# A change to a kernel

A Trainium2 kernel in raw Bass. Each change is traced through the code before it is run; then its result is given, and at the end why.

## The inputs

From the reference program:

~~~python
D_MODEL = 1024
BATCH = 1
SEQ = 256
DEPTH = 2
DEC_BATCH = 8
DEC_SEQ = 8
PAST_LEN = 256
PAGE_SIZE = 128
N_EVEN = (DEPTH + 1) // 2
N_ODD = DEPTH // 2
H_A = 4
DK_A = 128
DV_A = 128
CONV_A = 4
CHUNK_A = 64
QKV_A = H_A * (2 * DK_A + DV_A)
D_B = 512
CONV_B = 3
IN_EVEN = QKV_A + H_A * DV_A + 2 * H_A + 3 * D_B
CAT_EVEN = H_A * DV_A + D_B
H_C = 16
HD_C = 64
BRANCHES = ((128, 1), (512, 4), (2048, 16))
WINDOW_MAX = 2048
BAND_BLK = 128
N_GROUPS = 4
E_PER_GROUP = 8
TOP_K_IN_GROUP = 2
D_EXPERT = 256
EPS = 1e-6
kernel_name = 'hybrid_deltanet_shortconv_dilatedattn_hmoe_step'
~~~

The reference program's inputs, by name, type and shape:

~~~text
x_prompt: float32 [1, 256, 1024]
x_sample: float32 [8, 8, 1024]
state_a_ssm: float32 [1, 8, 4, 128, 128]
state_a_conv: float32 [1, 8, 3, 1536]
state_b_conv: float32 [1, 8, 2, 512]
cache_c_k: float32 [1, 8, 256, 16, 64]
cache_c_v: float32 [1, 8, 256, 16, 64]
c_prompt: float32 [1, 1024]
c_sample: float32 [8, 1024]
w_ada: float32 [2, 1024, 6144]
b_ada: float32 [2, 6144]
norm1: float32 [2, 1024]
norm2: float32 [2, 1024]
norm_f: float32 [1024]
w_in_even: float32 [1, 1024, 3592]
conv_a_w: float32 [1, 4, 1536]
a_log: float32 [1, 4]
dt_bias: float32 [1, 4]
o_gain_a: float32 [1, 128]
conv_b_w: float32 [1, 3, 512]
w_out_even: float32 [1, 1024, 1024]
w_qkv_odd: float32 [1, 1024, 3072]
w_out_odd: float32 [1, 1024, 1024]
w_router_group: float32 [2, 1024, 4]
b_router_group: float32 [2, 4]
w_router_expert: float32 [2, 1024, 32]
b_router_expert: float32 [2, 32]
w_exp_gate: float32 [2, 4, 8, 1024, 256]
w_exp_up: float32 [2, 4, 8, 1024, 256]
w_exp_down: float32 [2, 4, 8, 256, 1024]
~~~

## The kernel

This version passes the check below. Parts that the changes do not touch are left out, as marked.

~~~python
from contextlib import ExitStack
import numpy as np
import concourse.bass as bass
from concourse import mybir
F32 = mybir.dt.float32
F32R = mybir.dt.float32r
I32 = mybir.dt.int32
ALU = mybir.AluOpType
ACT = mybir.ActivationFunctionType
AX = mybir.AxisListType
P = 128
D = 1024
C = D // P
NP_, NS, NB = 256, 64, 8
LS = NS // NB
T = NP_ + NS
TT = [(0, 128), (128, 128), (256, 64)]
NCOND = 1 + NB
# ... lines 19 to 28 left out
SLOTS = 64
# ... lines 30 to 34 left out
PAIRS, QUADS = NG * NE // 2, NG * NE // 4
QS = 4 * SLOTS
# ... lines 37 to 47 left out
    same = (j // LS == i // LS)[:, :NS]
# ... lines 49 to 75 left out
def trunk_program(nc, I, O):
    at, n = {}, 0
    for k, v in constants().items():
        at[k] = (n, n + v.shape[1])
# ... lines 80 to 86 left out
    with ExitStack() as ctx:
        def sb(name, shape, dt=F32):
            return ctx.enter_context(nc.sbuf_tensor(name, shape, dt))
        def sem(name):
            return ctx.enter_context(nc.semaphore(name))
# ... lines 92 to 94 left out
        with nc.sbuf_tensor("hT", [P, C, T], F32) as hT, nc.sbuf_tensor("scratch", [P, C, T], F32) as scratch:
            pass
        with nc.sbuf_tensor("farA", [P, 2, 2, D], F32) as farA:
# ... lines 98 to 101 left out
        mod = sb("mod", [P, 2, 6, C, NCOND])
# ... lines 103 to 111 left out
        combine = [nc.dram_tensor(f"combine{l}", (2 * T, D), F32) for l in range(2)]
        tiny = sb("tiny", [P, 512])
        ARENA = 28080
        with nc.sbuf_tensor("arena", [P, ARENA], F32) as arena:
            pass
        BEFORE_PARTS = 11648
        with ExitStack() as split_parts:
            def part(name, shape, dt=F32R):
# ... lines 120 to 125 left out
        permT = sb("permT", [P, 2, T], F32R)
        with nc.sbuf_tensor("farB", [P, 2, D], F32) as farB:
            pass
        ysB = sb("ysB", [P, 2, D], F32R)
        HG_AT = 5 * D + 6 * QS + 2 * T + 2 * D
        MID_ROW_AT = HG_AT + 2 * C * QS
        sb("above_moe", [P, ARENA - HG_AT])
        def K(name, rows=P):
            a, b = at[name]
            return const[0:rows, a:b]
# ... lines 136 to 228 left out
        EXTRA_AT = [19008, 23104, 14912]
# ... lines 230 to 237 left out
        def ysplit(k):
            return ysA[:, k % 3, :, :] if k % 3 < 2 else ysB[:, :, :]
        def far_rows(k):
            return farA[:, k % 3, 0, :] if k % 3 < 2 else farB[:, 0, :]
        banks = ctx.enter_context(nc.psum_tensor("bank", [P, NBANK * 512], F32))
        bank = [banks[:, 512 * i:512 * i + 512] for i in range(NBANK)]
# ... lines 244 to 537 left out
                tiles(("row", *MID_PAIRS[0]), 1)
# ... lines 539 to 544 left out
                tiles(("row", *MID_PAIRS[1]), 1)
# ... lines 546 to 557 left out
        bank_full = [sem(f"bank_full{i}") for i in range(NBANK)]
# ... lines 559 to 581 left out
        slot_of, load_no, before = {}, {}, {}
# ... lines 583 to 604 left out
        unit_loaded = [sem(f"unit_loaded{i}") for i in range(R + 6)]
# ... lines 606 to 637 left out
        ld_const, ld_rowsM, ld_rows = sem("ld_const"), sem("ld_rowsM"), sem("ld_rows")
        ld_x, ld_small, ld_router1 = sem("ld_x"), sem("ld_small"), sem("ld_router1")
        ld_states, ld_amask = sem("ld_states"), sem("ld_amask")
        sent = sem("sent")
        ktok_sent = sem("ktok_sent")
        NROWSM, NROWS, NSMALL = 6, 4, 8
        half_used = sem("half_used")
        vstep, astep, pstep = sem("vstep"), sem("astep"), sem("pstep")
        y_sent = sem("y_sent")
        dve_results, act_results, pool_results = sem("dve_results"), sem("act_results"), sem("pool_results")
# ... lines 648 to 701 left out
        def result(who, name, ins):
            s, order = ORDER[who]
            assert order[name] == made[who], (who, name, order[name], made[who])
# ... lines 705 to 718 left out
        for pair in MID_PAIRS:
            reads(("row", *pair), ("act", ("row", *pair)))
            reads(("turn", *pair), ("dve", ("mod", *pair)))
# ... lines 722 to 731 left out
        PASS = ("perm", "gathered", "even", "odd", "slot_gate", "gate_taken", "gate_up", "silu", "hid", "turned", "hidT",
                "down", "y_hi", "y_lo", "turned_perm", "permT", "spread", "tmp", "added", "squared", "paired", "summed", "scaled", "y_turned")
        moe = {k: sem(f"moe_{k}") for k in PASS}
        more = [{k: sem(f"more{l}_{k}") for k in PASS + ("next",) + tuple(f"twin{i}" for i in range(NX))} for l in range(2)]
# ... lines 736 to 742 stand in the diff
            for u in range(24):
                unit_tile[ada_unit(l, u)] = tile_of["row", l, u // 2 * 2]
            for b in range(NB):
                unit_tile[cache_unit("K", b)] = tile_of["K", b, 1]
# ... lines 747 to 753 left out
        def wait_slot(sp, n):
            l = 1 if n >= unit_of["moe1"] else 0
            if slot_of[n] >= R and n >= unit_of["moe0"] and (before[n] is None or before[n] < unit_of["moe1"] <= n) \
                    and (l == 0 or slot_of[n] // 2 != 4):
                if l == 0:
                    after(sp, "dve", ("s", 1))
                    if slot_of[n] // 2 == NX - 1:
                        full(sp, out_tile(0, C - 1))
                else:
                    after(sp, "dve", ("sout", NB - 1))
                    after(sp, "act", ("aout", NB - 1))
# ... lines 765 to 767 left out
            for l, name in enumerate(("in", "qkv")):
                if 0 <= n - unit_of[name] < SPLIT_UNITS[l]:
                    after(sp, "dve", ("lo", l, 2 * (n - unit_of[name]) + 1))
                    return
            if n in unit_tile:
                full(sp, unit_tile[n])
# ... lines 774 to 776 left out
            sp.wait_ge(moe["gate_up" if j < 2 else "down"], PAIRS * l + k + 1)
# ... lines 778 to 782 left out
        def ada_half(n):
            l, u = divmod(n, 24)
            half, a = u % 2, 256 * (u - u % 2)
            return I["w_ada"][l].rearrange("(c p) n -> p c n", p=P)[:, NCG * half:NCG * half + NCG, a:a + 512]
# ... lines 787 to 802 left out
        def load_router(eng, l, s):
            for dst, src in ((wr[l][:, :, 0:4], I["w_router_group"][l].rearrange("(c p) n -> p c n", p=P)),
                             (wr[l][:, :, 4:36], I["w_router_expert"][l].rearrange("(c p) n -> p c n", p=P)),
                             (br[l][:, 0:4], I["b_router_group"][l:l + 1].to_broadcast([P, 4])),
                             (br[l][:, 4:36], I["b_router_expert"][l:l + 1].to_broadcast([P, 32]))):
# ... lines 808 to 821 stand in the diff
            AUX_ORDER += [("spread", q - 1, m) for m in range(C) if q] + [("perm", 2 * q), ("perm", 2 * q + 1)]
        AUX_ORDER += [("spread", QUADS - 1, m) for m in range(C)]
        def aux_bank(*at):
            return bank[AUX_BANKS[AUX_ORDER.index(at) % len(AUX_BANKS)]]
# ... lines 826 to 834 left out
        def _(sp):
            def load(n, src, width=256):
                wait_slot(sp, n)
                sp.dma_start(slot(n, width), src).then_inc(unit_loaded[slot_of[n]], 16)
            def load_experts(l, first, end):
                base = unit_of[f"moe{l}"]
                for x in range(first, end):
                    k, j = USER[x]
                    for w, (view, e) in enumerate(expert_parts(k)[2 * j:2 * j + 2]):
                        n = base + 2 * x + w
                        wait_slot(sp, n)
                        sp.dma_start(place_of(n), view[NG * NE * l + e])\
                          .then_inc(unit_loaded[slot_of[n]], 16)
            def load_more(l):
                after(sp, "dve", f"flag{l}")
                S = more[l]
                def load_pair(k):
                    for j, (view, e) in enumerate(expert_parts(k)):
                        sp.dma_start(spare_twin(l, k, j // 2)[:, j % 2, :], view[NG * NE * l + e])\
                          .then_inc(S[f"twin{(3 * k + j // 2) % NX}"], 16)
                v = sp.value_load(flag[:, :], min_val=0, max_val=1)
                with sp.If(v >= 1):
                    sp.wait_ge(moe["down"], PAIRS * (l + 1))
                    for k in range(PAIRS):
                        if k >= 2:
                            sp.wait_ge(S["down"], k - 1)
                        load_pair(k)
                    with sp.Fori(1, PASSES - 1) as i:
                        for k in range(PAIRS):
                            sp.wait_ge(S["down"], PAIRS * i + (k - 1))
                            load_pair(k)
                    sp.wait_ge(S["down"], PAIRS * (PASSES - 1))
            for dst, src in ((rowsM0[0:2], I["norm1"]), (rowsM0[2:4], I["norm2"]),
                             (rowsM0[4:5], I["norm_f"].rearrange("(a d) -> a d", a=1)),
                             (rowsM0[5:17], I["b_ada"].rearrange("l (j d) -> (l j) d", d=D)),
                             (rowsM0[17:18], I["c_prompt"]), (rowsM0[18:26], I["c_sample"])):
                sp.dma_start(dst, src).then_inc(ld_rowsM, 16)
            for l in range(2):
                if l == 0:
# ... lines 874 to 881 left out
                        load(unit_of["out0"] + u, wide(I["w_out_even"][0], 256 * u))
                    load_experts(0, 0, 2)
                    for m, a in MID_PAIRS:
# ... lines 885 to 890 stand in the diff
                        load(cache_unit("K", b), I["cache_c_k"][0, b].rearrange("(p a) h d -> p a (h d)", a=2), D)
                        for u in (HEAD_UNITS + 2 * b, HEAD_UNITS + 2 * b + 1):
                            load(ada_unit(1, u), ada_half(24 + u), 512)
                        load(cache_unit("V", b), I["cache_c_v"][0, b].rearrange("(p a) h d -> p a (h d)", a=2), D)
# ... lines 895 to 898 left out
            for i in (1, 3, 5):
                after(sp, "dve", ("yt", i))
                n = TT[i // 2][1]
                sp.dma_start(y_out(i), ytok[0:n, i // 2, 512:1024]).then_inc(y_sent, 16)
            sp.wait_ge(y_sent, 16 * 6)
        @block.gpsimd
        def _(pool):
            pool_steps = [0]
            def link(ins):
                pool_steps[0] += 1
                ins.then_inc(pstep, 1)
                pool.wait_ge(pstep, pool_steps[0])
            def norm_samples(tag):
                l, j = int(tag[0]), 0 if tag[1] == "1" else 3
                hs, xs = [x[:, :, NP_:T].rearrange("p c (b t) -> p c b t", b=NB) for x in (hT, xT)]
                of_token = rstd[:, NP_:T].rearrange("p (b t) -> p b t", b=NB).unsqueeze(1).to_broadcast([P, C, NB, LS])
                of_row = gainA[:, :, 1:NCOND].unsqueeze(3).to_broadcast([P, C, NB, LS])
                if tag == "01":
                    after(pool, "dve", f"rs{tag}")
                    part = tiny[:, :].rearrange("p (c b t) -> p c b t", c=C, b=NB)
                    link(pool.tensor_tensor(part, xs, of_token, ALU.mult))
                    after(pool, "dve", f"gain{tag}")
                    for i in range(4):
                        of = slice(2 * i, 2 * i + 2)
                        link(pool.tensor_tensor(hs[:, of], part[:, of], of_row[:, of], ALU.mult))
                        result("pool", f"hs{tag}_{i}", pool.tensor_tensor(
                            hs[:, of], hs[:, of], mod[:, l, j, of, 1:NCOND].unsqueeze(3).to_broadcast([P, 2, NB, LS]), ALU.add))
                    return
                else:
                    after(pool, "dve", f"gain{tag}")
                    link(pool.tensor_tensor(hs, xs, of_row, ALU.mult))
                    after(pool, "dve", f"rs{tag}")
                    link(pool.tensor_tensor(hs, hs, of_token, ALU.mult))
                result("pool", f"hs{tag}", pool.tensor_tensor(
                    hs, hs, mod[:, l, j, :, 1:NCOND].unsqueeze(3).to_broadcast([P, C, NB, LS]), ALU.add))
# ... lines 934 to 947 left out
            pool.dma_start(dtb[:, 0, :], I["dt_bias"][0:1].to_broadcast([P, 4])).then_inc(ld_small, 16)
            pool.dma_start(dtb[:, 1, :], I["a_log"][0:1].to_broadcast([P, 4])).then_inc(ld_small, 16)
            with nc.allow_non_contiguous_dma(reason="a column of 128 gains"):
                pool.dma_start(colsO[:, :], I["o_gain_a"].rearrange("a p -> p a")).then_inc(ld_small, 16)
            load_router(pool, 0, ld_small)
            for l in range(2):
                pool.dma_start(combine[l].ap().rearrange("(a p) d -> p a d", p=P),
                               I["amasks"][:, NACONST:NACONST + D].unsqueeze(1).to_broadcast([P, 2 * T // P, D]))\
                    .then_inc(zeroed, 16)
            def first_pass(l):
                for k in range(FAR):
                    pool.wait_ge(moe["gate_taken"], QUADS * l + k // 2 + 1)
                    pool.wait_ge(moe["y_hi"], PAIRS * l + k + 1)
                    pool.wait_ge(moe["y_lo"], PAIRS * l + k + 1)
                    pool.indirect_dma_start(combine[l].ap(), bass.IndirectOffsetOnAxis(rows_of[:, k:k + 1], 0),
# ... lines 963 to 965 left out
                    pool.wait_ge(scattered[b], 16 * SCATTERS[b] * (l + 1))
                pool.wait_ge(moe["gate_up"], PAIRS * l + FAR)
                for t in range(2):
# ... lines 969 to 985 stand in the diff
            pool.tensor_copy(s27[:, :, 0:3], ext[:, :, EP - 3:EP])
            for m in range(12):
                ins = pool.tensor_copy(s27[:, m, 3:27].rearrange("p (b j) -> p b j", b=NB), exts[:, m, :, ES - 3:ES])
# ... lines 989 to 1000 left out
            for h in range(H):
                pool.tensor_copy(kq[:, h, :, 0:LS], samples(cT[:, 4 + h, NP_:T]))
                ins = pool.tensor_copy(kq[:, h, :, LS:2 * LS], samples(qd[:, h, NP_:T]))
# ... lines 1004 to 1006 left out
            for h in range(H):
                last_rows = eG[:, h, NP_ + LS - 1:T:LS]
                result("pool", ("dec", h), pool.tensor_tensor(
                    states[:, :, h, :], states[:, :, h, :], last_rows.unsqueeze(2).to_broadcast([P, NB, P]), ALU.mult))
            after(pool, "act", ("u", 2))
            for h in range(H):
                if h >= 2:
                    full(pool, tile_of["ds", h - 2, 1])
                result("pool", ("ue", h), pool.tensor_tensor(
                    ue[h % 2], uu[0:NS, 2, h, :].unsqueeze(1).to_broadcast([NS, NB, P]),
                    K("batch_rows", NS).unsqueeze(2).to_broadcast([NS, NB, P]), ALU.mult))
# ... lines 1018 to 1039 left out
            for e in range(2):
                for r in range(2):
                    cells = qz[64 * e:64 * e + 64, :, 4 * r:4 * r + 4, 16 * r + 8 * e:16 * r + 8 * e + LS]
                    ins = pool.tensor_copy(cells, qkvT[64 * e:64 * e + 64, 4 * r:4 * r + 4, NP_:T]
# ... lines 1044 to 1046 left out
            result("pool", "qz", pool.tensor_copy(KT[:, :, 256:T], qkvT[:, 8:16, NP_:T]))
# ... lines 1048 to 1066 left out
        def _(pe):
            def I_(n):
                return K("ident")[0:n, 0:n]
# ... lines 1070 to 1080 left out
            def project_split(l, m, k):
                claim(pe, k)
                for c in range(C):
# ... lines 1084 to 1088 left out
                    at = 256 * (c % (C // 2)) + P * (m % 2)
# ... lines 1090 to 1106 left out
            def token_squares(out, c, first, last):
                for t, (a, n) in enumerate(TT):
                    ins = pe.matmul(out[0:n, t:t + 1], scratch[:, c, a:a + n], K("mean"), start=(first and t == 0),
                                    stop=last, skip_group_check=(t > 0))
                return ins
# ... lines 1112 to 1454 left out
            def router(l):
# ... lines 1456 to 1499 left out
                for t, (a, n) in enumerate(TT):
                    ins = pe.matmul(B(k)[:, 96:128], K("one", n).to_broadcast([n, P]), chosen[0:n, t, :], start=(t == 0), stop=(t == 2))
# ... lines 1502 to 1504 left out
                    keep_warm(tile_of[("row", *MID_PAIRS[1])], 1)
                else:
                    keep_warm(tile_of[f"rt{l}"], 3)
            def first_pass(l):
                def gather(q, j):
                    if q or j >= 2:
                        pe.wait_ge(moe["odd" if j % 2 else "even"], 2 * QUADS * l + 2 * q + j // 2)
                    for c in (2 * j, 2 * j + 1):
                        out = bank[5 + j % 2][:, QS * (c % 2):QS * (c % 2) + QS]
# ... lines 1514 to 1554 left out
                def turn(k):
                    pe.wait_ge(moe["hid"], PAIRS * l + k + 1)
                    for f in range(2):
                        ins = pe.transpose(bank[GU_BANKS[k % 2]][:, P * f:P * f + P], hid[:, P * f:P * f + P], I_(P))
                    ins.then_inc(moe["turned"], 1)
                def down(k):
                    x, loaded = expert_twin(l, k, 2)
                    for s, n in loaded:
                        pe.wait_ge(s, n)
                    pe.wait_ge(moe["hidT"], PAIRS * l + k + 1)
# ... lines 1565 to 1576 stand in the diff
                    for t, (a, n) in enumerate(TT):
                        ins = pe.transpose(bank[AUX_BANKS[1 + h]][:, a:a + n],
# ... lines 1579 to 1598 stand in the diff
                        for x in range(2):
                            ins = pe.matmul(bank[AUX_BANKS[m % len(AUX_BANKS)]][:, 0:T],
                                            ysplit(FAR + h)[:, x, P * m:P * m + P], permT[:, h, :],
                                            start=(h == 0 and x == 0), stop=(h == 1 and x == 1))
# ... lines 1603 to 1607 left out
                for k in range(PAIRS):
# ... lines 1609 to 1618 left out
                            slot_gates(q)
                    if k == FAR - 1:
                        for h in range(2):
# ... lines 1622 to 1637 stand in the diff
                        pe.transpose(bank[(5, 2)[t] + m // 4][:, P * (m % 4):P * (m % 4) + P],
                                     yT[:, m, P * t:P * t + P], I_(P))
                for m in range(C):
                    spread(m)
                    if m >= 4 and m % 2 == 0:
                        squares_sum(m // 2 - 2)
                    if l == 1 and m >= 2:
                        turn_y(m - 2)
# ... lines 1646 to 1652 stand in the diff
                        b = aux_bank("spread", QUADS - 1, C - 2 + m // 4)
                        ins = pe.transpose(b[0:NS, P * (m % 4):P * (m % 4) + P], yT[:, m, NP_:T], I_(P))
                    ins.then_inc(S["y_turned"], 1)
            def expert_pass(S, l, i):
                def aux(what, *at):
                    x = AUX_ORDER.index((what, *at))
                    if x >= len(AUX_BANKS):
                        was, *old = AUX_ORDER[x - len(AUX_BANKS)]
                        if was == "spread":
                            pe.wait_ge(S["added"], 8 * QUADS * i + 8 * old[0] + old[1] + 1)
                        else:
                            pe.wait_ge(S["permT"], PAIRS * i + old[0] + 1)
                    return bank[AUX_BANKS[x % len(AUX_BANKS)]]
                def gather(q, j):
                    if q or j >= 2:
                        pe.wait_ge(S["odd" if j % 2 else "even"], 2 * QUADS * i + 2 * q + j // 2)
                    for c in (2 * j, 2 * j + 1):
                        out = bank[5 + j % 2][:, QS * (c % 2):QS * (c % 2) + QS]
# ... lines 1671 to 1702 left out
                def turn(k):
                    pe.wait_ge(S["hid"], PAIRS * i + k + 1)
                    for f in range(2):
                        ins = pe.transpose(bank[0][:, P * f:P * f + P], hid[:, P * f:P * f + P], I_(P))
                    ins.then_inc(S["turned"], 1)
                def down(k):
# ... lines 1709 to 1711 left out
                    if k:
                        pe.wait_ge(S["y_lo"], PAIRS * i + k)
                    for f in range(2):
                        for d in range(2):
                            for w in range(2):
                                rows = slice(SLOTS * w, SLOTS * w + SLOTS)
                                ins = pe.matmul(bank[2 + d][rows, :], hidT[:, P * f + SLOTS * w:P * f + SLOTS * w + SLOTS],
                                                x[:, w, D * f + 512 * d:D * f + 512 * d + 512], start=(f == 0), stop=(f == 1))
                    ins.then_inc(S["down"], 1)
# ... lines 1721 to 1725 left out
                def spread(q, m):
                    if m == 0:
                        pe.wait_ge(S["y_lo"], PAIRS * i + 2 * q + 2)
                        pe.wait_ge(S["permT"], PAIRS * i + 2 * q + 2)
# ... lines 1730 to 1790 left out
        def _(act):
            steps = [0]
            def link(ins):
                steps[0] += 1
                ins.then_inc(astep, 1)
                act.wait_ge(astep, steps[0])
# ... lines 1797 to 1805 left out
            def copy(dst, src):
                return act.activation(dst, src, ACT.Copy)
# ... lines 1808 to 1862 left out
                k = tile_of["row", l, u]
# ... lines 1864 to 1953 left out
                        k = tile_of["P", i[0], t]
# ... lines 1955 to 1974 left out
            def mixer1():
                for m in range(24):
                    k = tile_of["qkv"] + m
                    full(act, k)
                    result("act", ("qkv", m), copy(qkvT[:, m, :], B(k)[:, 0:T]))
                    if m + NH < 24:
                        split_half(1, m + NH)
                for i in range(6):
# ... lines 1983 to 1986 left out
                    result("act", ("ktok", i), copy(dst[:, 512 * (i % 2):512 * (i % 2) + 512], B(k)[0:n, :]))
                for what, *i in steps_of("mixer1", "act"):
# ... lines 1989 to 2000 left out
                    elif what == "apT":
                        k = tile_of["T", n]
# ... lines 2003 to 2005 left out
                        result("act", step, copy(pT, B2(k).rearrange("p (e j) -> p e j", e=2)[:, :, 0:384]))
                    elif what == "aout":
                        k = tile_of["O", n]
                        full(act, k)
                        result("act", step, copy(attnT[:, n, 0:NP_], B(k)[:, 0:NP_]))
                    elif what == "kt":
                        k = tile_of["K", n, i[1]]
                        full(act, k)
                        result("act", step, copy(KT[:, 4 * i[1]:4 * i[1] + 4, 0:256],
# ... lines 2015 to 2018 left out
                    elif what == "spT":
                        k = tile_of["Ts", n]
                        full(act, k)
                        copy(pTS[:, 0:256], B(k)[:, 0:256])
                        result("act", step, copy(pTS[0:NS, 256:384], B(k)[0:NS, 256:384]))
            def first_pass(l):
                def take_gathered(q, j):
# ... lines 2026 to 2028 left out
                    copy(hg[:, q % 2, 2 * j:2 * j + 2, :].rearrange("p c s -> p (c s)"), bank[5][:, :]).then_inc(moe["even"], 1)
# ... lines 2030 to 2036 left out
                for k in range(PAIRS):
# ... lines 2038 to 2041 left out
                    act.wait_ge(moe["turned"], PAIRS * l + k + 1)
                    copy(hidT, bank[GU_BANKS[k % 2]][:, 0:256]).then_inc(moe["hidT"], 1)
                    if k == FAR - 1:
# ... lines 2045 to 2052 stand in the diff
                        copy(ysplit(k)[:, 0, :], banks[:, 1024:2048]).then_inc(moe["y_hi"], 1)
                last_squares(moe, l, l, C * l)
            def last_squares(S, l, i, added):
                act.activation(spare[:, :], K("one"), ACT.Sqrt)
                for m in range(C):
                    act.wait_ge(S["added"], added + m + 1)
                    act.activation(scratch[:, m, :], xT[:, m, :], ACT.Square).then_inc(S["squared"], 1)
                    if l == 1:
                        act.activation(yT[:, m, :], xT[:, m, :], ACT.Copy, scale=cols[:, m, 4:5]).then_inc(S["scaled"], 1)
            def expert_pass(S, l, i):
                def take_gathered(q, j):
# ... lines 2064 to 2066 left out
                    copy(hg[:, q % 2, 2 * j:2 * j + 2, :].rearrange("p c s -> p (c s)"), bank[5][:, :]).then_inc(S["even"], 1)
                for j in (0, 2):
                    take_gathered(0, j)
                for q in range(QUADS):
                    for h in range(2):
# ... lines 2072 to 2077 left out
                        copy(hidT, bank[0][:, 0:256]).then_inc(S["hidT"], 1)
                        if h == 1:
                            for j in range(2):
                                act.wait_ge(S["turned_perm"], PAIRS * i + 2 * q + j + 1)
                                copy(permT[:, j, :], aux_bank("perm", 2 * q + j)[:, 0:T]).then_inc(S["permT"], 1)
                        act.wait_ge(S["down"], PAIRS * i + k + 1)
                        copy(ysplit(k)[:, 0, :], banks[:, 1024:2048]).then_inc(S["y_hi"], 1)
                last_squares(S, l, i, 8 * QUADS * i + 8 * (QUADS - 1))
                act.wait_ge(S["summed"], i + 1)
                if l == 1:
                    act.wait_ge(S["y_turned"], i + 1)
            def experts(l):
                k = tile_of[f"lg{l}"]
                full(act, k)
                copy(logits[:, 0:T], B(k)[0:36, 0:T])
                result("act", f"lg{l}", copy(logits[:, T:], B(k)[0:36, NP_:T]))
                for i in range(6):
                    k = tile_of[f"ht{l}"] + i
                    full(act, k)
                    result("act", (f"ht{l}", i), copy(token_part(htokh[:, :, :], i), by_eighth(B(k)[:, :])))
# ... lines 2098 to 2109 left out
            for what, *i in steps_of("head", "act"):
                if what == "cond":
                    after(act, "dve", ("cols", 0))
                    result("act", ("cond",), act.activation(condT[:, :, 0:NCOND], cols[:, :, 17:26], ACT.Silu))
# ... lines 2114 to 2120 left out
            for l in range(2):
                if l:
                    act.wait_ge(moe["summed"], 1)
# ... lines 2124 to 2132 left out
            act.wait_ge(moe["summed"], 2)
# ... lines 2134 to 2143 left out
        def _(dve):
            steps = [0]
            def link(ins):
                steps[0] += 1
                ins.then_inc(vstep, 1)
                dve.wait_ge(vstep, steps[0])
            def mul(out, a, b):
                return dve.tensor_tensor(out, a, b, ALU.mult)
            def add(out, a, b):
                return dve.tensor_tensor(out, a, b, ALU.add)
            def stt(out, a, s, b, op0, op1, **kw):
                return dve.scalar_tensor_tensor(out, a, s, b, op0, op1, **kw)
# ... lines 2156 to 2332 left out
                        k = tile_of["at", t]
# ... lines 2334 to 2350 left out
                            full(dve, tile_of["P", i[0] // 2, t])
# ... lines 2352 to 2443 left out
                        k = tile_of["S", n]
# ... lines 2445 to 2482 left out
            def router(l):
# ... lines 2484 to 2514 left out
                link(stt(el, oh1, NEG, el, ALU.mult, ALU.add))
                link(first_of(oh2, el, m2, tmp8, topv, 8))
                result("dve", f"rt2{l}", dve.tensor_tensor(rt[:, 300:303], m2, m1, ALU.subtract))
                both = v3(320, 8)
                link(add(both, oh1, oh2))
                for t in range(3):
                    ins = mul(chosen[:, t, :].rearrange("p (g e) -> p g e", g=NG),
                              both[:, t, :].unsqueeze(1).to_broadcast([P, NG, NE]), b3(onehot[:, t, :], NE))
# ... lines 2523 to 2527 left out
                stt(rank, B(k)[:, 0:96].rearrange("p (t n) -> p t n", t=3), 1000.0, chosen, ALU.add, ALU.mult)
# ... lines 2529 to 2531 left out
            def low_part(l, i):
                after(dve, "act", (f"ht{l}", i))
                k = tile_of[f"ht{l}"] + i
                rows, low = (slice(0, P), htokl) if i < 4 else (slice(NS, P), htokh)
                result("dve", (f"hk{l}", i), dve.tensor_tensor(
                    token_part(low[rows], i), by_eighth(B(k)[rows, :]),
                    token_part(htokh[rows], i).bitcast(F32), ALU.subtract))
            def router_gates(l):
# ... lines 2540 to 2546 left out
                link(mul(number, both, b3(K("row"), 8)))
                link(stt(number, oh2, float(T), number, ALU.mult, ALU.add))
                for t in range(3):
                    mul(gates[:, t, NG * NE:].rearrange("p (g e) -> p g e", g=NG),
                        number[:, t, :].unsqueeze(1).to_broadcast([P, NG, NE]), b3(onehot[:, t, :], NE))
# ... lines 2552 to 2554 left out
                link(mul(w1, w1, psum_))
                link(dve.reciprocal(w1, w1))
                link(mul(w2, w1, r_))
                link(mul(oh1, oh1, b3(w1, 8)))
                link(mul(oh2, oh2, b3(w2, 8)))
                link(add(oh1, oh1, oh2))
                for t in range(3):
                    ins = mul(gates[:, t, 0:NG * NE].rearrange("p (g e) -> p g e", g=NG),
                              oh1[:, t, :].unsqueeze(1).to_broadcast([P, NG, NE]), b3(onehot[:, t, :], NE))
                result("dve", f"gates{l}", ins)
                result("dve", f"flag{l}", dve.tensor_scalar(flag[:, :], rt[0:1, 30:31], SLOTS + 0.5, None, ALU.is_gt))
            def slot_table(q):
                for t in range(3):
                    ins = dve.tensor_tensor(perm[:, q % 2, t, :].rearrange("p (e s) -> p e s", e=4),
                                            K("iota")[:, 0:SLOTS].unsqueeze(1).to_broadcast([P, 4, SLOTS]),
                                            b3(rank[:, t, 4 * q:4 * q + 4], SLOTS), ALU.is_equal)
                return ins
            def last_adds(S, i, add_spread):
                def pair_squares(p):
                    dve.wait_ge(S["squared"], C * i + 2 * p + 2)
                    add(scratch[:, 2 * p + 1, :], scratch[:, 2 * p + 1, :], scratch[:, 2 * p, :]).then_inc(S["paired"], 1)
                for m in range(C):
# ... lines 2577 to 2583 stand in the diff
                        dve.wait_ge(moe["slot_gate"], QUADS * l + q - 1)
                    slot_table(q).then_inc(moe["perm"], 1)
                def take_gathered(q, j):
                    dve.wait_ge(moe["gathered"], 4 * QUADS * l + 4 * q + j + 1)
# ... lines 2588 to 2595 left out
                def gated(k):
                    dve.wait_ge(moe["silu"], PAIRS * l + k + 1)
                    dve.wait_ge(moe["gate_taken"], QUADS * l + k // 2 + 1)
                    if k:
                        dve.wait_ge(moe["turned"], PAIRS * l + k)
# ... lines 2601 to 2617 stand in the diff
                    n = C * l + m + 1
                    dve.wait_ge(moe["spread"], n)
                    tmp, ins = residual(l, m, bank[AUX_BANKS[m % len(AUX_BANKS)]], 5)
                    ins.then_inc(moe["tmp"], 1)
                    dve.wait_ge(moe["tmp"], n)
                    add(xT[:, m, NP_:T], xT[:, m, NP_:T], tmp).then_inc(moe["added"], 1)
# ... lines 2624 to 2629 left out
                for k in range(PAIRS):
                    gated(k)
                    q, j = gathered_next(k)
                    if q < QUADS:
                        take_gathered(q, j + 1)
                        if j:
                            take_gates(q)
# ... lines 2637 to 2643 stand in the diff
                        dve.tensor_copy(far_rows(k)[:, 512:1024], bank[3][:, :]).then_inc(moe["y_lo"], 1)
                    else:
# ... lines 2646 to 2653 stand in the diff
            def expert_pass(S, l, i):
                def build(q):
                    if q >= 2:
                        dve.wait_ge(S["turned_perm"], PAIRS * i + 2 * q - 2)
# ... lines 2658 to 2667 left out
                def add_spread(q, m):
# ... lines 2669 to 2673 left out
                    add(xT[:, m, NP_:T], xT[:, m, NP_:T], tmp).then_inc(S["added"], 1)
# ... lines 2675 to 2681 left out
                for q in range(QUADS):
                    for h in range(2):
# ... lines 2684 to 2686 left out
                        stt(hid.rearrange("p (f x) -> p x f", f=2), sg.rearrange("p (x f) -> p x f", f=2), gslot[:, k:k + 1],
                            bank[0][:, 256:512].rearrange("p (x f) -> p x f", f=2), ALU.mult, ALU.mult).then_inc(S["hid"], 1)
# ... lines 2689 to 2698 left out
                        dve.wait_ge(S["y_hi"], PAIRS * i + k + 1)
                        dve.tensor_tensor(ysplit(k)[:, 1, :], banks[:, 1024:2048], ysplit(k)[:, 0, :].bitcast(F32),
                                          ALU.subtract).then_inc(S["y_lo"], 1)
# ... lines 2702 to 2712 left out
            for what, *i in steps_of("head", "dve"):
                step = (what, *i)
                if what == "mod":
                    mod_step(*i)
                    continue
# ... lines 2718 to 2789 left out
    ins = {name: nc.dram_tensor(f"in_{name}_dram", a.shape, _mybir.dt.from_np(a.dtype), kind="ExternalInput").ap()
           for name, a in given.items()}
# ... lines 2792 to 2796 left out
~~~

## The check

Each version is built for the chip and then run in the instruction-level simulator with its race detector on. The run must end, and the outputs must be finite and agree with the reference within bounds. A version can fail by a data race, a semaphore race, a deadlock, NaN or inf, wrong values, a read of memory that it has not written, or a refusal by the build. The simulator fills memory that was never written with NaN and refuses most reads of bytes that still belong to an earlier tile. The race detector takes semaphore waits and drains, with what follows from them, as order. Queue order serves between TensorE's matmuls and transposes, except in the row-tile case below; on another engine it does not order a compute instruction's write after an earlier compute instruction's read, whatever the distance. It also counts as data races, when nothing orders them, two engines on one PSUM bank and 32-partition quadrant, reads included; two matmuls from different row tiles of one tiling mode into one bank and quadrant; and two Pool instructions in which different Q7 cores both read or both write the same 16 partitions, the cores being counted from each operand's start partition. A wait on an engine's compute instruction covers its earlier compute instructions. Most reads of SBUF or PSUM bytes last written under another tensor's name are refused, padding included.

## Change 1, to the kernel above

~~~diff
--- before.py
+++ after.py
@@ -736,7 +736,9 @@
         zeroed = sem("zeroed")
         scattered = [sem(f"scattered{i}") for i in range(3)]
         fold_loaded = [sem(f"fold_loaded{i}") for i in range(3)]
-        fold_summed, folded, fold_added = sem("fold_summed"), sem("folded"), sem("fold_added")
+        fold_summed = [sem(f"fold_summed{i}") for i in range(3)]
+        folded, fold_added = sem("folded"), sem("fold_added")
+        half_down, half_hi, half_lo = sem("half_down"), sem("half_hi"), sem("half_lo")
         SCATTERS = [len(range(b, FAR, 3)) for b in range(3)]
         unit_tile = {}
         for l in range(2):
@@ -808,14 +810,18 @@
                 eng.dma_start(dst, src).then_inc(s, 16)
         GU_BANKS = (0, 1)
         GATES_BANK = 7
+        SAMPLE_FOLD_AT = HG_AT + 2 * C * QS
+        assert SAMPLE_FOLD_AT + D <= min(EXTRA_AT)
         fold_rows = [hg[:, 0, :, :].rearrange("p c s -> p (c s)").rearrange("p (x d) -> p x d", x=2),
-                     farA[:, 1, :, :]]
+                     farA[:, 1, :, :],
+                     arena[:, SAMPLE_FOLD_AT:SAMPLE_FOLD_AT + D].rearrange("p (x d) -> p x d", x=2)]
         def buffer_sent(eng, l, k):
             eng.wait_ge(scattered[k % 3], 16 * (SCATTERS[k % 3] * l + k // 3))
         def gathered_next(k):
             return k // 2 + 1, 2 * (k % 2)
         AUX_BANKS = (1, 4, 7)
         GATHER_BANKS = (5, 6)
+        FOLD_BANKS = (GATHER_BANKS, AUX_BANKS[1:])
         logits = scratch[:, :, :].rearrange("p c t -> p (c t)")[0:36, 0:3 * P]
         AUX_ORDER = []
         for q in range(QUADS):
@@ -885,6 +891,8 @@
                         for u in (a, a + 1):
                             load(ada_unit(m, u), ada_half(24 * m + u), 512)
                 else:
+                    for t in range(3):
+                        sp.wait_ge(fold_loaded[t], 64 if t == 2 else 32)
                     for u in range(12):
                         load(unit_of["qkv"] + u, wide(I["w_qkv_odd"][0], 256 * u))
                     for b in range(NB):
@@ -969,17 +977,15 @@
                     for x in range(2):
                         pool.dma_start(fold_rows[t][:, x, :], combine[l].ap()[T * x + P * t:T * x + P * t + P])\
                             .then_inc(fold_loaded[t], 16)
-                for t in range(2):
-                    pool.wait_ge(fold_loaded[t], 32 * (l + 1))
+                for half in range(2):
+                    for x in range(2):
+                        pool.dma_start(fold_rows[2][NS * half:NS * half + NS, x, :],
+                                       combine[l].ap()[T * x + NP_:T * x + T, 512 * half:512 * half + 512])\
+                            .then_inc(fold_loaded[2], 16)
+                for t in (0, 2):
+                    pool.wait_ge(fold_loaded[t], (64 if t == 2 else 32) * (l + 1))
                     pool.tensor_tensor(fold_rows[t][:, 0, :], fold_rows[t][:, 0, :], fold_rows[t][:, 1, :], ALU.add)\
-                        .then_inc(fold_summed, 1)
-                pool.wait_ge(folded, 3 * l + 1)
-                for x in range(2):
-                    pool.dma_start(fold_rows[0][0:NS, x, :], combine[l].ap()[T * x + NP_:T * x + T])\
-                        .then_inc(fold_loaded[2], 16)
-                pool.wait_ge(fold_loaded[2], 32 * (l + 1))
-                pool.tensor_tensor(fold_rows[0][0:NS, 0, :], fold_rows[0][0:NS, 0, :], fold_rows[0][0:NS, 1, :], ALU.add)\
-                    .then_inc(fold_summed, 1)
+                        .then_inc(fold_summed[t], 1)
             after(pool, "act", ("ext", 11))
             s27 = stg.rearrange("p (m r) -> p m r", m=12)
             s18 = stgb.rearrange("p (m r) -> p m r", m=4)
@@ -1565,12 +1571,14 @@
                     if k:
                         pe.wait_ge(moe["y_hi"], PAIRS * l + k)
                         pe.wait_ge(moe["y_lo"], PAIRS * l + k)
-                    for f in range(2):
-                        for d in range(2):
+                    for d in range(2):
+                        for f in range(2):
                             for w in range(2):
                                 rows = slice(SLOTS * w, SLOTS * w + SLOTS)
                                 ins = pe.matmul(bank[2 + d][rows, :], hidT[:, P * f + SLOTS * w:P * f + SLOTS * w + SLOTS],
                                                 x[:, w, D * f + 512 * d:D * f + 512 * d + 512], start=(f == 0), stop=(f == 1))
+                        if d == 0 and k == PAIRS - 1:
+                            ins.then_inc(half_down, 1)
                     ins.then_inc(moe["down"], 1)
                 def turn_perm(h):
                     pe.wait_ge(moe["gate_taken"], QUADS * (l + 1))
@@ -1579,20 +1587,32 @@
                                            perm[0:n, (QUADS - 1) % 2, t, P * h:P * h + P].bitcast(F32), I_(n))
                     ins.then_inc(moe["turned_perm"], 1)
                 def fold(t):
-                    pe.wait_ge(fold_summed, 3 * l + t + 1)
-                    if t:
-                        pe.wait_ge(fold_added, 3 * l + t)
+                    pe.wait_ge(fold_summed[t], l + 1)
+                    if t == 1:
+                        pe.wait_ge(moe["permT"], 2 * (l + 1))
+                    if t == 2:
+                        pe.wait_ge(fold_added, 3 * l + 1)
                     for m in range(C):
+                        at = NS * (m // 4)
                         if t < 2:
-                            ins = pe.transpose(bank[5 + m // 4][:, P * (m % 4):P * (m % 4) + P],
+                            ins = pe.transpose(bank[FOLD_BANKS[t][m // 4]][:, P * (m % 4):P * (m % 4) + P],
                                                fold_rows[t][:, 0, P * m:P * m + P], I_(P))
-                            continue
-                        ins = pe.transpose(bank[5][:, NS * m:NS * m + NS], fold_rows[0][0:NS, 0, P * m:P * m + P], I_(NS))
+                        else:
+                            ins = pe.transpose(bank[FOLD_BANKS[0][0]][:, NS * m:NS * m + NS],
+                                               fold_rows[2][at:at + NS, 0, P * (m % 4):P * (m % 4) + P],
+                                               K("ident")[at:at + NS, at:at + NS])
+                        if m == C // 2 - 1:
+                            ins.then_inc(folded, 1)
                     ins.then_inc(folded, 1)
                 def spread(m):
                     if m == 0:
+                        pe.wait_ge(moe["y_lo"], PAIRS * l + PAIRS - 1)
+                        pe.wait_ge(half_lo, l + 1)
+                        pe.wait_ge(moe["permT"], 2 * (l + 1))
+                    if m == 1:
+                        pe.wait_ge(fold_added, 3 * l + 2)
+                    if m == 4:
                         pe.wait_ge(moe["y_lo"], PAIRS * (l + 1))
-                        pe.wait_ge(moe["permT"], 2 * (l + 1))
                     if m >= len(AUX_BANKS):
                         pe.wait_ge(moe["added"], C * l + m - len(AUX_BANKS) + 1)
                     for h in range(2):
@@ -1622,16 +1642,19 @@
                             turn_perm(h)
                     if k == PAIRS - 1:
                         fold(0)
+                        fold(1)
                     down(k)
-                fold(1)
                 fold(2)
                 last_spread(moe, l, l, spread)
             def last_spread(S, l, i, spread):
                 def squares_sum(p):
-                    pe.wait_ge(S["paired"], C // 2 * i + p + 1)
-                    ins = token_squares(bank[0], 2 * p + 1, p == 0, p == C // 2 - 1)
-                    if p == C // 2 - 1:
-                        ins.then_inc(S["summed"], 1)
+                    pe.wait_ge(S["paired"], (C // 2 - 1) * i + p + 1)
+                    token_squares(bank[0], 2 * p + 1, p == 0, False)
+                def last_two_squares():
+                    for c in (C - 2, C - 1):
+                        pe.wait_ge(S["squared"], C * i + c + 1)
+                        ins = token_squares(bank[0], c, False, c == C - 1)
+                    ins.then_inc(S["summed"], 1)
                 def turn_y(m):
                     pe.wait_ge(S["scaled"], C * (0 if S is moe else i) + m + 1)
                     for t in range(2):
@@ -1646,7 +1669,7 @@
                 squares_sum(C // 2 - 2)
                 if l == 1:
                     turn_y(C - 2)
-                squares_sum(C // 2 - 1)
+                last_two_squares()
                 if l == 1:
                     turn_y(C - 1)
                     for m in range(C):
@@ -2045,8 +2068,14 @@
                         for h in range(2):
                             act.wait_ge(moe["turned_perm"], 2 * l + h + 1)
                             copy(permT[:, h, :], bank[AUX_BANKS[1 + h]][:, 0:T]).then_inc(moe["permT"], 1)
+                    buffer_sent(act, l, k)
+                    if k == PAIRS - 1:
+                        act.wait_ge(half_down, l + 1)
+                        copy(ysplit(k)[:, 0, 0:512], bank[2][:, :]).then_inc(half_hi, 1)
+                        act.wait_ge(moe["down"], PAIRS * l + k + 1)
+                        copy(ysplit(k)[:, 0, 512:1024], bank[3][:, :]).then_inc(moe["y_hi"], 1)
+                        continue
                     act.wait_ge(moe["down"], PAIRS * l + k + 1)
-                    buffer_sent(act, l, k)
                     if k < FAR:
                         copy(far_rows(k)[:, 0:512], bank[2][:, :]).then_inc(moe["y_hi"], 1)
                     else:
@@ -2577,7 +2606,6 @@
                     add_spread(m)
                     if m >= 2 and m % 2 == 0:
                         pair_squares(m // 2 - 1)
-                pair_squares(C // 2 - 1)
             def first_pass(l):
                 def build(q):
                     if q >= 2:
@@ -2601,17 +2629,22 @@
                     stt(hid.rearrange("p (f x) -> p x f", f=2), sg.rearrange("p (x f) -> p x f", f=2), gslot[:, k:k + 1],
                         bank[GU_BANKS[k % 2]][:, 256:512].rearrange("p (x f) -> p x f", f=2), ALU.mult, ALU.mult)\
                         .then_inc(moe["hid"], 1)
+                def sum_fold(t):
+                    dve.wait_ge(fold_loaded[t], 32 * (l + 1))
+                    add(fold_rows[t][:, 0, :], fold_rows[t][:, 0, :], fold_rows[t][:, 1, :]).then_inc(fold_summed[t], 1)
                 def add_fold(t):
-                    dve.wait_ge(folded, 3 * l + t + 1)
                     if t < 2:
                         for m in range(C):
+                            if m % 4 == 0:
+                                dve.wait_ge(folded, 6 * l + 2 * t + m // 4 + 1)
                             x = xT[:, m, P * t:P * t + P]
-                            ins = stt(x, bank[5 + m // 4][:, P * (m % 4):P * (m % 4) + P], mod[:, l, 5, m, 0:1], x,
-                                      ALU.mult, ALU.add)
+                            ins = stt(x, bank[FOLD_BANKS[t][m // 4]][:, P * (m % 4):P * (m % 4) + P],
+                                      mod[:, l, 5, m, 0:1], x, ALU.mult, ALU.add)
                         ins.then_inc(fold_added, 1)
                         return
+                    dve.wait_ge(folded, 6 * l + 6)
                     part = tiny[:, :].rearrange("p (c b t) -> p c b t", c=C, b=NB)
-                    link(mul(part, bank[5][:, :].rearrange("p (c b t) -> p c b t", c=C, b=NB),
+                    link(mul(part, bank[FOLD_BANKS[0][0]][:, :].rearrange("p (c b t) -> p c b t", c=C, b=NB),
                              mod[:, l, 5, :, 1:NCOND].unsqueeze(3).to_broadcast([P, C, NB, LS])))
                     add(xT[:, :, NP_:T], xT[:, :, NP_:T], tiny[:, :].rearrange("p (c t) -> p c t", c=C)).then_inc(fold_added, 1)
                 def add_spread(m):
@@ -2637,7 +2670,17 @@
                             if q + 1 < QUADS:
                                 build(q + 1)
                     if k == PAIRS - 1:
+                        sum_fold(1)
                         add_fold(0)
+                        add_fold(1)
+                        y = ysplit(k)
+                        dve.wait_ge(half_hi, l + 1)
+                        dve.tensor_tensor(y[:, 1, 0:512], bank[2][:, :], y[:, 0, 0:512].bitcast(F32),
+                                          ALU.subtract).then_inc(half_lo, 1)
+                        dve.wait_ge(moe["y_hi"], PAIRS * l + k + 1)
+                        dve.tensor_tensor(y[:, 1, 512:1024], bank[3][:, :], y[:, 0, 512:1024].bitcast(F32),
+                                          ALU.subtract).then_inc(moe["y_lo"], 1)
+                        continue
                     dve.wait_ge(moe["down"], PAIRS * l + k + 1)
                     if k < FAR:
                         buffer_sent(dve, l, k)
@@ -2646,8 +2689,7 @@
                         dve.wait_ge(moe["y_hi"], PAIRS * l + k + 1)
                         dve.tensor_tensor(ysplit(k)[:, 1, :], banks[:, 1024:2048], ysplit(k)[:, 0, :].bitcast(F32),
                                           ALU.subtract).then_inc(moe["y_lo"], 1)
-                for t in (1, 2):
-                    add_fold(t)
+                add_fold(2)
                 dve.wait_ge(fold_added, 3 * (l + 1))
                 last_adds(moe, l, add_spread)
                 dve.wait_ge(moe["added"], C * (l + 1))
~~~

### Trace

1. The diff, in order.
- Semaphores: `fold_summed` becomes a list of three; `half_down`, `half_hi`, `half_lo` are new.
- `fold_rows[2]` is a new arena view at `SAMPLE_FOLD_AT`. `FOLD_BANKS` is ((5, 6), (4, 7)).
- SP waits on `fold_loaded` before the qkv loads.
- Pool loads the 64 sample rows as two column halves on partitions 0-63 and 64-127, and adds folds 0 and 2. Its `folded` wait goes.
- PE `down` puts `d` outside `f` and signals a half at k = 15.
- PE `fold` uses new banks, identities and `folded` counts. `spread` gets finer waits. `fold(1)` moves before `down`.
- The last squares go unpaired; `paired` is 3 per pass.
- ACT: `buffer_sent` is earlier, and k = 15 is copied in halves.
- DVE: `sum_fold(1)`, `add_fold` in halves, and k = 15 in halves.

2. Arena space. HG_AT = 5120 + 1536 + 640 + 2048 = 9344, and 2·C·QS = 4096, so `SAMPLE_FOLD_AT` = 13440. It ends at 14464, below min(EXTRA_AT) = 14912. The start equals MID_ROW_AT. Can a mid row still be in use there? PE's uses of those rows appear to precede the first pass, and Pool's loads follow `pool.wait_ge(moe["gate_up"], PAIRS * l + FAR)`. The mid-row lines themselves are left out, so only that order is taken.

3. Are all bytes of `fold_rows[2]` written before the add? The view is [128, 2, 512]. For half 0 and 1 and x 0 and 1, a [64, 512] block lands on partitions 0-63 or 64-127. That is four DMAs of 16, and `(64 if t == 2 else 32) * (l + 1)` is the full count. The Pool add starts at partition 0 for all operands, so its cores keep their own partitions.

4. SP's new wait: does it deadlock? The fold loads of layer 0 need only its experts, which SP queued earlier in program order. The layer 1 increments need moe1 loads that follow this wait, so 32 and 64 can only be met by layer 0.

5. ACT's early `buffer_sent`. `spread` takes `ysplit(FAR + h)` for h = 0, 1, so FAR = 14 and SCATTERS = 5, 5, 4. For k = 15 it waits `scattered[0]` at 16·(5l + 5); for k = 14, `scattered[2]` at 16·(4l + 4). Scatter k − 3 needs only `y_hi` and `y_lo` of k − 3, which ACT and DVE have already passed. No cycle arises.

6. `down` with `d` outside. In bank 2, each 64-row half gets f = 0 with start, then f = 1. The two w write different quadrants, so neither start clears the other. At k = 15 the last bank 2 matmul raises `half_down`. ACT copies bank 2 while PE fills bank 3; DVE reads bank 2 after `half_hi` while ACT may read bank 3. DVE takes bank 3 after `y_hi`. The banks never coincide unordered.

7. Folds 0 and 1. PE `fold(0)` waits `fold_summed[0]` (Pool) and fills banks 5 and 6. `fold(1)` waits `fold_summed[1]`, raised by DVE's `sum_fold(1)` after `gated(15)`, and `permT` 2(l + 1), which frees banks 4 and 7 from `turn_perm`. DVE then needs `folded` at 6l + 1, 2, 3, 4, which PE raises at m = 3 and m = 7 of each fold. DVE only afterwards waits `half_hi`, and PE reaches `down(15)` after `fold(1)` without needing `add_fold`. No cycle is visible.

8. `spread`. m = 0 uses bank 1, whose readers precede `hidT`, on which `down(15)` waits. m = 1 uses bank 4 and m = 2 bank 7, and `pe.wait_ge(fold_added, 3 * l + 2)` orders both after `add_fold(1)`. Columns 0-511 of the last y need `half_lo`; m = 4 waits for the whole `y_lo`. That is closed.

9. `fold(2)`. It waits `fold_summed[2]` and `fold_added` 3l + 1, so bank 5 is free of fold 0. The transposes are `pe.transpose(bank[FOLD_BANKS[0][0]][:, NS * m:NS * m + NS], fold_rows[2][at:at + NS, 0, ...], K("ident")[at:at + NS, at:at + NS])` with `at = NS * (m // 4)`.
- m = 0: input partitions 0-63, output bank 5, all 128 partitions, columns 0-63.
- m = 3: input 0-63, columns 192-255; then `folded` is incremented.
- m = 4: input partitions 64-127, identity [64:128, 64:128], output bank 5, columns 256-319.
- m = 7: input 64-127, columns 448-511.

Does the contraction's start partition matter? The Trainium skill's TensorE page takes the row tile from where the operands start in SBUF. With K = 64, m = 0 to 3 run in the row tile at 0 and m = 4 to 7 in the row tile at 64. Both sets are 64-row tiles with 128 output partitions, so the tiling mode is the same.

10. Is there an order between m = 3 and m = 4? The only line between them is `ins.then_inc(folded, 1)`, an increment, not a wait. PE does not wait on `folded`. The skill's PSUM page says different row tiles must not access the same bank at the same time, and that two such TensorE writes into one bank and quadrant raise a collision; software must order them. The check states that TensorE queue order does not serve across row tiles. The columns are disjoint, but the conflict is by bank and quadrant, and all four quadrants of bank 5 are shared. The code before used `fold_rows[0][0:NS, ...]` for every m, one row tile only, so this exposure is new.

11. Could an earlier failure hide it? The remaining count is squares: DVE pairs p = 0, 1, 2, and PE waits 3i + p + 1, then squares 6 and 7 by `squared`. `stop` falls on c = 7, with `start` only at p = 0. That matches. DVE's `add_fold(2)` waits 6l + 6, raised by m = 7, so its read follows all eight transposes; this orders the reader, not the two row tiles.

12. Weighing. Space, semaphore counts and the waits around banks 1 to 7 close on printed lines. The one open place is `fold(2)`: eight transposes from row tiles 0 and 64 into bank 5, with no wait between m = 3 and m = 4. It is met on every run that reaches the end of layer 0's first pass. The forecast is a data race reported there, as a PSUM bank conflict between two TensorE instructions.

Verdict before the run: it fails with a data race (chance of passing: 7 in 100).

### Result

The version failed with a data race.

~~~text
PsumBankConflict: PSUM bank conflict (core 0): PE WRITE(bank) and the earlier PE WRITE(bank) both use PSUM bank 5, partitions 0-31, and nothing orders them: the earlier instruction is PE instruction #2106 and engine PE is only synchronized with PE instructions through #2086. PSUM collision: two Tensor Engine matmuls from different row tiles (stationary operands at SBUF partitions 0 and 64, tiling mode 64x128) write the same PSUM bank quadrant (partitions 0-127 and 0-127) without ordering. The PE array runs different row tiles of one tiling mode concurrently; on trn2 this is NRT error 1004 (PSUM_COLLISION) at 4 or more fp32 columns per matmul and silently wrong sums at 1-2 columns.
Prior Instruction I-4390 :  PE Matmult out=[dt.float32@bank_set+2752:[[4096, 128], [1, 64]]] in=[dt.float32@const_set:[[1567, 64], [1, 64]], dt.float32@arena_set+13824:[[28080, 64], [1, 128]]] start_tensor_calc=True stop_tensor_calc=True is_transpose=True tile_size=(64, 128) tile_position=(0, 0)  update:S[folded]++1
Current Instruction I-4391 :  PE Matmult out=[dt.float32@bank_set+2816:[[4096, 128], [1, 64]]] in=[dt.float32@const_set+100352:[[1567, 64], [1, 64]], dt.float32@arena_set+1810560:[[28080, 64], [1, 128]]] start_tensor_calc=True stop_tensor_calc=True is_transpose=True tile_size=(64, 128) tile_position=(64, 0) 
~~~

## Trying a fix

Steps 9 and 10 found it. I-4390 at `tile_position=(0, 0)` is m = 3, with its `folded` update; I-4391 at (64, 0) is m = 4. Both write bank 5, at columns 192 and 256, unordered. Each row tile needs its own bank; bank 6 is free after `fold_added` 3l + 1.

~~~diff
--- before.py
+++ after.py
@@ -1599,5 +1599,5 @@
                                                fold_rows[t][:, 0, P * m:P * m + P], I_(P))
                         else:
-                            ins = pe.transpose(bank[FOLD_BANKS[0][0]][:, NS * m:NS * m + NS],
+                            ins = pe.transpose(bank[FOLD_BANKS[0][m // 4]][:, NS * m:NS * m + NS],
                                                fold_rows[2][at:at + NS, 0, P * (m % 4):P * (m % 4) + P],
                                                K("ident")[at:at + NS, at:at + NS])
@@ -2645,6 +2645,10 @@
                     dve.wait_ge(folded, 6 * l + 6)
                     part = tiny[:, :].rearrange("p (c b t) -> p c b t", c=C, b=NB)
-                    link(mul(part, bank[FOLD_BANKS[0][0]][:, :].rearrange("p (c b t) -> p c b t", c=C, b=NB),
-                             mod[:, l, 5, :, 1:NCOND].unsqueeze(3).to_broadcast([P, C, NB, LS])))
+                    for i in range(2):
+                        of = slice(4 * i, 4 * i + 4)
+                        rows = bank[FOLD_BANKS[0][i]][:, :].rearrange("p (c b t) -> p c b t", c=C, b=NB)
+                        ins = mul(part[:, of], rows[:, of],
+                                  mod[:, l, 5, of, 1:NCOND].unsqueeze(3).to_broadcast([P, 4, NB, LS]))
+                    link(ins)
                     add(xT[:, :, NP_:T], xT[:, :, NP_:T], tiny[:, :].rearrange("p (c t) -> p c t", c=C)).then_inc(fold_added, 1)
                 def add_spread(m):
~~~

Row tile 0 now writes only bank 5 and row tile 64 only bank 6. `fold_added` 3l + 1 covers the reads of both by `add_fold(0)`. DVE reads each half from its own bank after `folded` 6l + 6, and the one `link` on the second product covers the first and keeps the `vstep` count. `turn_y` reaches banks 5 and 6 only behind `scaled`, hence later. The remaining risk is a second fault in left-out lines, such as arena reuse. Chance of passing: 82 in 100.

The patched version passed the check.

The pass confirms that two banks end the conflict in both layers; the patched version was not run on a chip. It cures the fault and keeps the change's layout. The sentence "Each row tile needs its own bank" above is too strong: a real wait between m = 3 and m = 4 would also order the writes. The single wait at `folded` 6l + 6 gives up starting DVE's first product while m = 4 to 7 run. The printed code shows no other place to mend.

## Why change 1 failed

The deciding rule is that different row tiles of one tiling mode may not write one bank and quadrant unordered. The check states it, and so does the Trainium skill's PSUM page, which leaves the ordering to software; disjoint columns do not help.

The old code read `fold_rows[0][0:NS, 0, ...]` for every m, one row tile, so queue order served. On a chip that page measures error 1004 at 4 or more fp32 columns, and here each write has 64.

The trace in hindsight. Steps 9 and 10 decided it, and both hold.

Step 5 is false in "Scatter k − 3 needs only `y_hi` and `y_lo` of k − 3": Pool also waits `pool.wait_ge(moe["gate_taken"], QUADS * l + k // 2 + 1)`, which for scatter 12 is 8l + 7 and for scatter 11 is 8l + 6.

Step 2 took the end of mid-row use from left-out lines, and step 4 took part of SP's load order likewise, so step 12 is false in saying that space closes on printed lines. The patched version keeps the early `buffer_sent`, SP's new waits and the arena view, so its pass settles those doubts for the check.

To carry over. When transposes or matmuls with fewer than 128 contraction rows are moved to operands that start at different SBUF partitions, work out each one's row tile. Where different row tiles of one tiling mode would write one PSUM bank and quadrant, give them separate banks or quadrants, or put a real wait or an explicit drain between the writes, since an increment alone orders nothing.
